# Filler matmuls in the routing phase, and later issue of the third expert's gate weights

A Trainium2 kernel in raw Bass, reviewed for correctness before it was run.

## The reference

~~~python
import jax, jax.numpy as jnp
from jax import lax
import numpy as np
D_MODEL = 1024
BATCH = 1
SEQ = 512
DEPTH = 1
DEC_BATCH = 8
DEC_SEQ = 4
PAST_LEN = 512
PAGE_SIZE = 128
HEAD_DIM = 64
ATTN_PATTERNS = ((128, 1), (512, 4), (2048, 16))
N_ATTN_GROUPS = len(ATTN_PATTERNS)
HEADS_PER_GROUP = 4
N_HEADS = N_ATTN_GROUPS * HEADS_PER_GROUP
ATTN_WIDTH = N_HEADS * HEAD_DIM
ATTN_MIX_WIDTH = HEADS_PER_GROUP * HEAD_DIM
ROT_DIM = HEAD_DIM // 4
ROPE_THETA = 500000.0
CONV_CH = D_MODEL // 2
CONV_WIDTH = 31
N_BRANCHES = 2
IN_WIDTH = 3 * ATTN_WIDTH + 2 * CONV_CH + N_BRANCHES * D_MODEL
N_EXPERT_GROUPS = 4
EXPERTS_PER_GROUP = 8
N_EXPERTS = N_EXPERT_GROUPS * EXPERTS_PER_GROUP
TOP_K = 2
D_EXPERT = D_MODEL // 2
MOE_BLOCK = 128
DN_ALPHA = (2 * DEPTH) ** 0.25
DN_BETA = (8 * DEPTH) ** -0.25
LN_EPS = 1e-5
SCALE = HEAD_DIM ** -0.5
NEG_INF = -1e30
kernel_name = "dilated_conv_hier_moe_decoder_step"
def layer_norm(x, g, b):
    xf = x.astype(jnp.float32)
    mu = jnp.mean(xf, -1, keepdims=True)
    var = jnp.mean(jnp.square(xf - mu), -1, keepdims=True)
    return ((xf - mu) * lax.rsqrt(var + LN_EPS) * g.astype(jnp.float32) + b.astype(jnp.float32)).astype(x.dtype)
def partial_rotary(x, pos):
    half = ROT_DIM // 2
    inv_freq = ROPE_THETA ** (-jnp.arange(half, dtype=jnp.float32) / half)
    ang = pos.astype(jnp.float32)[:, None] * inv_freq[None, :]
    cos, sin = jnp.cos(ang)[:, None, :], jnp.sin(ang)[:, None, :]
    xr = x[..., :ROT_DIM].astype(jnp.float32)
    x1, x2 = xr[..., :half], xr[..., half:]
    rot = jnp.concatenate([x1 * cos - x2 * sin, x2 * cos + x1 * sin], -1).astype(x.dtype)
    return jnp.concatenate([rot, x[..., ROT_DIM:]], -1)
def project_inputs(x, w_in, b_in, pos):
    z = x @ w_in + b_in
    sizes = [ATTN_WIDTH] * 3 + [CONV_CH, CONV_CH, N_BRANCHES * D_MODEL]
    q, k, v, ua, ub, gate_logits = jnp.split(z, np.cumsum(sizes)[:-1].tolist(), axis=-1)
    hs = x.shape[:-1] + (N_HEADS, HEAD_DIM)
    q = partial_rotary(q.reshape(hs), pos)
    k = partial_rotary(k.reshape(hs), pos)
    u = ua * jax.nn.sigmoid(ub)
    return q, k, v.reshape(hs), u, gate_logits
def masked_softmax_stats(s):
    m = jnp.max(s, -1, keepdims=True)
    p = jnp.exp(s - m)
    l = jnp.sum(p, -1, keepdims=True)
    return p / l, (m + jnp.log(l))[..., 0]
def dilated_group_prompt(q, k, v, dil, steps):
    B, S, H, E = q.shape
    L = S // dil
    nb = -(-L // steps)
    Lp = nb * steps
    def to_blocks(t):
        t = t.reshape(B, L, dil, H, E).transpose(0, 2, 1, 3, 4)
        t = jnp.pad(t, ((0, 0), (0, 0), (0, Lp - L), (0, 0), (0, 0)))
        return t.reshape(B, dil, nb, steps, H, E)
    qb, kb, vb = to_blocks(q), to_blocks(k), to_blocks(v)
    def with_prev(t):
        prev = jnp.pad(t[:, :, :-1], ((0, 0), (0, 0), (1, 0), (0, 0), (0, 0), (0, 0)))
        return jnp.concatenate([prev, t], axis=3)
    kw, vw = with_prev(kb), with_prev(vb)
    s = jnp.einsum('bdnqhe,bdnkhe->bdnhqk', qb, kw, preferred_element_type=jnp.float32) * SCALE
    qi = jnp.arange(steps)[:, None]
    kj = jnp.arange(2 * steps)[None, :]
    band = (kj >= qi) & (kj <= qi + steps)
    has_prev = (jnp.arange(nb) > 0)[:, None, None] | (kj >= steps)[None]
    mask = (band[None] & has_prev)[:, None]
    p, lse = masked_softmax_stats(jnp.where(mask, s, NEG_INF))
    o = jnp.einsum('bdnhqk,bdnkhe->bdnqhe', p, vw.astype(jnp.float32))
    o = o.reshape(B, dil, Lp, H, E)[:, :, :L].transpose(0, 2, 1, 3, 4).reshape(B, S, H, E)
    lse = jnp.swapaxes(lse, -1, -2).reshape(B, dil, Lp, H)[:, :, :L].transpose(0, 2, 1, 3).reshape(B, S, H)
    return o, lse
def dilated_group_sample(q, k, v, cache_kv, window, dil):
    steps = window // dil
    T = q.shape[1]
    Wb = cache_kv.shape[1]
    full = jnp.concatenate([cache_kv, jnp.stack([k, v], axis=2).astype(cache_kv.dtype)], axis=1)
    idx = Wb + jnp.arange(T)[:, None] - dil * jnp.arange(steps + 1)[None, :]
    valid = idx >= 0
    sel = full[:, jnp.maximum(idx, 0)]
    s = jnp.einsum('bthe,btkhe->bthk', q, sel[:, :, :, 0], preferred_element_type=jnp.float32) * SCALE
    p, lse = masked_softmax_stats(jnp.where(valid[:, None, :], s, NEG_INF))
    o = jnp.einsum('bthk,btkhe->bthe', p, sel[:, :, :, 1].astype(jnp.float32))
    keep = min(window, Wb + T)
    return o, lse, full[:, -keep:]
def combine_groups(outs, lses):
    o = jnp.stack(outs, axis=-3)
    lse = jnp.stack(lses, axis=-2)
    w = jax.nn.softmax(lse, axis=-2)
    mixed = jnp.sum(o * w[..., None], axis=-3)
    return mixed.reshape(mixed.shape[:-2] + (ATTN_MIX_WIDTH,))
def causal_depthwise(u_ext, w_dw, b_dw):
    out = lax.conv_general_dilated(u_ext, w_dw[:, None, :].astype(u_ext.dtype), (1,), 'VALID',
                                   dimension_numbers=('NWC', 'WIO', 'NWC'), feature_group_count=CONV_CH)
    return out + b_dw
def mix_prompt(x, w_in, b_in, w_dw, b_dw):
    S = x.shape[1]
    q, k, v, u, gate_logits = project_inputs(x, w_in, b_in, jnp.arange(S))
    outs, lses, kv_states = [], [], []
    for g, (window, dil) in enumerate(ATTN_PATTERNS):
        hs = slice(g * HEADS_PER_GROUP, (g + 1) * HEADS_PER_GROUP)
        o, lse = dilated_group_prompt(q[:, :, hs], k[:, :, hs], v[:, :, hs], dil, window // dil)
        outs.append(o)
        lses.append(lse)
        kv_states.append(jnp.stack([k[:, :, hs], v[:, :, hs]], axis=2)[:, -min(window, S):])
    attn = combine_groups(outs, lses).astype(x.dtype)
    conv = causal_depthwise(jnp.pad(u, ((0, 0), (CONV_WIDTH - 1, 0), (0, 0))), w_dw, b_dw)
    return attn, conv, gate_logits, kv_states, u[:, -(CONV_WIDTH - 1):]
def mix_sample(x, kv_caches, conv_state, w_in, b_in, w_dw, b_dw):
    T = x.shape[1]
    q, k, v, u, gate_logits = project_inputs(x, w_in, b_in, PAST_LEN + jnp.arange(T))
    outs, lses, kv_states = [], [], []
    for g, (window, dil) in enumerate(ATTN_PATTERNS):
        hs = slice(g * HEADS_PER_GROUP, (g + 1) * HEADS_PER_GROUP)
        o, lse, kv_new = dilated_group_sample(q[:, :, hs], k[:, :, hs], v[:, :, hs], kv_caches[g], window, dil)
        outs.append(o)
        lses.append(lse)
        kv_states.append(kv_new)
    attn = combine_groups(outs, lses).astype(x.dtype)
    u_ext = jnp.concatenate([conv_state.astype(u.dtype), u], axis=1)
    conv = causal_depthwise(u_ext, w_dw, b_dw)
    return attn, conv, gate_logits, kv_states, u_ext[:, -(CONV_WIDTH - 1):]
def hierarchical_moe(h, w_rg, b_rg, w_re, b_re, w_eg, w_eu, w_ed):
    xt = h.reshape(-1, D_MODEL)
    N = xt.shape[0]
    xf = xt.astype(jnp.float32)
    g_logits = xf @ w_rg.astype(jnp.float32) + b_rg.astype(jnp.float32)
    g_sel = jnp.argmax(g_logits, axis=-1)
    p_g = jnp.take_along_axis(jax.nn.softmax(g_logits, -1), g_sel[:, None], 1)
    e_logits = (xf @ w_re.astype(jnp.float32) + b_re.astype(jnp.float32)).reshape(N, N_EXPERT_GROUPS, EXPERTS_PER_GROUP)
    e_logits = jnp.take_along_axis(e_logits, g_sel[:, None, None], 1)[:, 0]
    top_v, top_i = lax.top_k(e_logits, TOP_K)
    gate = p_g * jax.nn.softmax(top_v, -1)
    expert = g_sel[:, None] * EXPERTS_PER_GROUP + top_i
    A = N * TOP_K
    e_flat = expert.reshape(A)
    order = jnp.argsort(e_flat)
    e_s = e_flat[order]
    tok_s = (jnp.arange(A) // TOP_K)[order]
    gate_s = gate.reshape(A)[order]
    counts = jnp.bincount(e_flat, length=N_EXPERTS)
    padded = ((counts + MOE_BLOCK - 1) // MOE_BLOCK) * MOE_BLOCK
    pad_end = jnp.cumsum(padded)
    pad_start = pad_end - padded
    start = jnp.cumsum(counts) - counts
    dest = pad_start[e_s] + jnp.arange(A) - start[e_s]
    n_blocks = -(-A // MOE_BLOCK) + N_EXPERTS
    rows = n_blocks * MOE_BLOCK
    buf = jnp.zeros((rows, D_MODEL), xt.dtype).at[dest].set(xt[tok_s])
    block_expert = jnp.minimum(jnp.searchsorted(pad_end, jnp.arange(n_blocks) * MOE_BLOCK, side='right'), N_EXPERTS - 1)
    def expert_block(args):
        xb, e = args
        return (jax.nn.silu(xb @ w_eg[e]) * (xb @ w_eu[e])) @ w_ed[e]
    yb = lax.map(expert_block, (buf.reshape(n_blocks, MOE_BLOCK, D_MODEL), block_expert)).reshape(rows, D_MODEL)
    y_rows = yb[dest] * gate_s[:, None].astype(yb.dtype)
    out = jnp.zeros((N, D_MODEL), yb.dtype).at[tok_s].add(y_rows)
    return out.reshape(h.shape)
def merge_and_channel_mix(x, attn, conv, gate_logits, conv_ln_g, conv_ln_b, w_conv_out, b_conv_out, w_attn_out,
                          w_o, ln1_g, ln1_b, w_rg, b_rg, w_re, b_re, w_eg, w_eu, w_ed, ln2_g, ln2_b):
    branch_c = jax.nn.silu(layer_norm(conv, conv_ln_g, conv_ln_b)) @ w_conv_out + b_conv_out
    branch_a = attn @ w_attn_out
    g_a, g_c = jnp.split(jax.nn.sigmoid(gate_logits), 2, axis=-1)
    y = (g_a * branch_a + g_c * branch_c) @ w_o
    h = layer_norm(DN_ALPHA * x + y, ln1_g, ln1_b)
    return layer_norm(DN_ALPHA * h + hierarchical_moe(h, w_rg, b_rg, w_re, b_re, w_eg, w_eu, w_ed), ln2_g, ln2_b)
def setup_inputs(seed: int = 0) -> dict:
    key = jax.random.key(seed)
    ks = jax.random.split(key, 32)
    def nrm(k, shape, scale=1.0):
        return scale * jax.random.normal(k, shape, jnp.float32)
    L = DEPTH
    wb = [min(w, PAST_LEN) for w, _ in ATTN_PATTERNS]
    kvs = (HEADS_PER_GROUP, HEAD_DIM)
    return {
        "x_prompt": nrm(ks[0], (BATCH, SEQ, D_MODEL)),
        "x_sample": nrm(ks[1], (DEC_BATCH, DEC_SEQ, D_MODEL)),
        "cache_kv_w128": nrm(ks[2], (L, DEC_BATCH, wb[0], 2) + kvs),
        "cache_kv_w512": nrm(ks[3], (L, DEC_BATCH, wb[1], 2) + kvs),
        "cache_kv_w2048": nrm(ks[4], (L, DEC_BATCH, wb[2], 2) + kvs),
        "state_conv": nrm(ks[5], (L, DEC_BATCH, CONV_WIDTH - 1, CONV_CH), 0.5),
        "w_in": nrm(ks[6], (L, D_MODEL, IN_WIDTH), D_MODEL ** -0.5),
        "b_in": nrm(ks[7], (L, IN_WIDTH), 0.01),
        "w_dw": nrm(ks[8], (L, CONV_WIDTH, CONV_CH), CONV_WIDTH ** -0.5),
        "b_dw": nrm(ks[9], (L, CONV_CH), 0.01),
        "conv_ln_g": 1.0 + nrm(ks[10], (L, CONV_CH), 0.01),
        "conv_ln_b": nrm(ks[11], (L, CONV_CH), 0.01),
        "w_conv_out": nrm(ks[12], (L, CONV_CH, D_MODEL), CONV_CH ** -0.5),
        "b_conv_out": nrm(ks[13], (L, D_MODEL), 0.01),
        "w_attn_out": nrm(ks[14], (L, ATTN_MIX_WIDTH, D_MODEL), ATTN_MIX_WIDTH ** -0.5),
        "w_o": nrm(ks[15], (L, D_MODEL, D_MODEL), DN_BETA * D_MODEL ** -0.5),
        "ln1_g": 1.0 + nrm(ks[16], (L, D_MODEL), 0.01),
        "ln1_b": nrm(ks[17], (L, D_MODEL), 0.01),
        "w_router_group": nrm(ks[18], (L, D_MODEL, N_EXPERT_GROUPS), D_MODEL ** -0.5),
        "b_router_group": nrm(ks[19], (L, N_EXPERT_GROUPS), 0.01),
        "w_router_expert": nrm(ks[20], (L, D_MODEL, N_EXPERTS), D_MODEL ** -0.5),
        "b_router_expert": nrm(ks[21], (L, N_EXPERTS), 0.01),
        "w_expert_gate": nrm(ks[22], (L, N_EXPERTS, D_MODEL, D_EXPERT), D_MODEL ** -0.5),
        "w_expert_up": nrm(ks[23], (L, N_EXPERTS, D_MODEL, D_EXPERT), D_MODEL ** -0.5),
        "w_expert_down": nrm(ks[24], (L, N_EXPERTS, D_EXPERT, D_MODEL), DN_BETA * D_EXPERT ** -0.5),
        "ln2_g": 1.0 + nrm(ks[25], (L, D_MODEL), 0.01),
        "ln2_b": nrm(ks[26], (L, D_MODEL), 0.01),
    }
def reference(x_prompt, x_sample, cache_kv_w128, cache_kv_w512, cache_kv_w2048, state_conv, w_in, b_in, w_dw,
              b_dw, conv_ln_g, conv_ln_b, w_conv_out, b_conv_out, w_attn_out, w_o, ln1_g, ln1_b, w_router_group,
              b_router_group, w_router_expert, b_router_expert, w_expert_gate, w_expert_up, w_expert_down,
              ln2_g, ln2_b):
    y_prompt, y_sample = x_prompt, x_sample
    kvp = [[], [], []]
    kvs = [[], [], []]
    convp, convs = [], []
    for l in range(DEPTH):
        tail = (conv_ln_g[l], conv_ln_b[l], w_conv_out[l], b_conv_out[l], w_attn_out[l], w_o[l], ln1_g[l], ln1_b[l],
                w_router_group[l], b_router_group[l], w_router_expert[l], b_router_expert[l], w_expert_gate[l],
                w_expert_up[l], w_expert_down[l], ln2_g[l], ln2_b[l])
        a, c, gl, kv_new, conv_new = mix_prompt(y_prompt, w_in[l], b_in[l], w_dw[l], b_dw[l])
        y_prompt = merge_and_channel_mix(y_prompt, a, c, gl, *tail)
        for g in range(N_ATTN_GROUPS):
            kvp[g].append(kv_new[g])
        convp.append(conv_new)
        caches = (cache_kv_w128[l], cache_kv_w512[l], cache_kv_w2048[l])
        a, c, gl, kv_new, conv_new = mix_sample(y_sample, caches, state_conv[l], w_in[l], b_in[l], w_dw[l], b_dw[l])
        y_sample = merge_and_channel_mix(y_sample, a, c, gl, *tail)
        for g in range(N_ATTN_GROUPS):
            kvs[g].append(kv_new[g])
        convs.append(conv_new)
    kv_w128_prompt = jnp.stack(kvp[0])
    kv_w512_prompt = jnp.stack(kvp[1])
    kv_w2048_prompt = jnp.stack(kvp[2])
    conv_prompt = jnp.stack(convp)
    kv_w128_sample = jnp.stack(kvs[0])
    kv_w512_sample = jnp.stack(kvs[1])
    kv_w2048_sample = jnp.stack(kvs[2])
    conv_sample = jnp.stack(convs)
    return (y_prompt, y_sample, kv_w128_prompt, kv_w512_prompt, kv_w2048_prompt, conv_prompt,
            kv_w128_sample, kv_w512_sample, kv_w2048_sample, conv_sample)
_drawn_inputs = setup_inputs
def setup_inputs(seed=0):
    import zlib
    import numpy as np
    out = dict(_drawn_inputs(seed))
    spreads = {}
    factors = {'b_in': 5.443,
     'b_dw': 5.793,
     'conv_ln_g': 8.0,
     'conv_ln_b': 8.0,
     'b_conv_out': 7.525,
     'ln1_g': 3.571,
     'b_router_group': 6.779,
     'b_router_expert': 8.0,
     'ln2_g': 5.565,
     'ln2_b': 5.604}
    for name, (base, spread) in spreads.items():
        noise = np.random.default_rng([zlib.crc32(name.encode()), seed]).standard_normal(out[name].shape)
        drawn = base * np.exp(spread * noise) if base else spread * noise
        out[name] = __import__('jax').numpy.asarray(drawn.astype(out[name].dtype))
    for name, factor in factors.items():
        out[name] = (out[name] * factor).astype(out[name].dtype)
    return out
~~~

## The kernel before

This version passed the check below.

Parts that the change does not touch are left out, as marked.

~~~python
from contextlib import ExitStack
import numpy as np
import concourse.bass as bass
from concourse import mybir
from concourse.alu_op_type import AluOpType as ALU
F32 = mybir.dt.float32
F32R = mybir.dt.float32r
BF16 = mybir.dt.bfloat16
I32 = mybir.dt.int32
ACT = mybir.ActivationFunctionType
AX_X = mybir.AxisListType.X
P = 128
D = 1024
KD = D // P
SEQ, NB, NT = 512, 8, 4
NS = NB * NT
N = SEQ + NS
HALF = N // 2
IN_W = 5376
MT = IN_W // P
Q0, K0, V0, UA0, UB0, G0 = 0, 6, 12, 18, 22, 26
CT = 4
CC = CT * P
TAPS = 31
PAD = TAPS - 1
HEADS, HD = 4, 64
WIN = (128, 512, 2048)
PAST = 512
ALPHA = 2 ** 0.25
EPS = 1e-5
SCALE = HD ** -0.5
NEG = -1e30
NGRP, NPER = 4, 8
NE = NGRP * NPER
FE = 512
KF = FE // P
BLK = 96
OVER = (2 * N) // BLK
NBLK = NE + OVER
LEVELS = (N - 1) // BLK
SLOTS = 3
BIG, REST = 64, 32
R, RB = REST, BLK // REST
GROUPS = P // REST
QD = D // GROUPS
LOOP = range(3, 27)
SLOT_USES = [len(range(s, NE, 3)) for s in range(3)]
OOB = 1 << 20
SMALL = 1
TILES = [(r * P, P) for r in range(SEQ // P)]
TILES.insert(SMALL, (SEQ, NS))
NTT = len(TILES)
SKEYS = 3 * P + 3 * NS
PKEYS = SEQ + 2 * P
def constants():
    half = HD // 8
    order = np.arange(SEQ).reshape(P, 4).T.ravel()
    pos = np.concatenate([order, np.tile(PAST + np.arange(NT), NB)]).astype(np.float32)
# ... lines 59 to 70 left out
    rows = np.tile(np.concatenate([np.arange(BLK), np.arange(NBLK), np.arange(NE)]).astype(np.float32), (P, 1))
# ... lines 72 to 89 left out
C_COS, C_SIN = 0, N
C_EYE = 2 * N
C_ROWS = C_EYE + 3 * P
NROWS = BLK + NBLK + NE + 2 * NTT
C_PM = C_ROWS + NROWS
C_SM = C_PM + 4 * SEQ + 2 * P
C_END = C_SM + SKEYS
def build(nc, a, o):
    y_prompt, y_sample, kv0p, kv1p, kv2p, conv_p, kv0s, kv1s, kv2s, conv_s = o
    h_dram = nc.dram_tensor("h_rows", [N, D], F32, kind="Internal").ap()
    y_dram = nc.dram_tensor("expert_rows", [N, D], F32, kind="Internal").ap()
# ... lines 101 to 107 left out
    with ExitStack() as ctx:
        def sb(name, cols, dt=F32, parts=P):
            return ctx.enter_context(nc.sbuf_tensor(name, [parts, cols], dt))
        def sem(name):
            return ctx.enter_context(nc.semaphore(name))
        with nc.sbuf_tensor("region_a", [P, 12288], F32) as ea, nc.sbuf_tensor("region_b", [P, 12288], F32) as eb, nc.sbuf_tensor("z_conv_gates", [P, (MT - V0 - 6) * N], F32) as z2, \
             nc.sbuf_tensor("x_columns", [P, KD * N], F32) as xt_t, nc.sbuf_tensor("scratch", [P, 3256], F32) as sc, \
             nc.sbuf_tensor("attn_columns", [P, 2 * N], F32) as at_t:
# ... lines 116 to 129 left out
        ps = ctx.enter_context(nc.psum_tensor("ps", [P, 8, 512], F32))
# ... lines 131 to 154 left out
        XQ, XK = 4, KD // 4
# ... lines 156 to 162 left out
        WHOLE = 4
# ... lines 164 to 182 left out
        onesm = sb("ones_mean", P)[:, :]
        onesb = sb("ones_count", P, BF16)[:, :]
        beforeb = sb("before_count", P, BF16)[:, :]
        nmx_p, l_p = small[:, 0:16], small[:, 16:32]
# ... lines 187 to 216 left out
        NK = 2 * NTT
# ... lines 218 to 227 left out
        COUNT_BANK = [0] * (NTT - 1) + [6]
        OUT_BANK = {0: 0, 2: 2, 3: 0, 4: 2}
        LAST_ORDER = [SMALL, *(t for t in range(NTT) if t != SMALL)]
# ... lines 231 to 300 left out
        over_chain = sem("over_chain")
        gathered = [sem(f"gathered{s}") for s in range(SLOTS)]
        scattered = [sem(f"scattered{s}") for s in range(SLOTS)]
        idx_set_e, xgt_sb, big_ps, rest_ps, big_act, rest_act, big_hid, rest_hid = (
# ... lines 305 to 317 left out
        U_PAIRS = [0, 2, 1, 3]
        U_TILES = [2 * pair + c for pair in U_PAIRS for c in range(2)]
# ... lines 320 to 337 left out
        STORES = 3 + 1 + NT + 3 * NT
        @block.sync
        def _(sp_e):
# ... lines 341 to 395 left out
            sp_e.dma_start(wco, a["w_conv_out"][0].rearrange("(k p) n -> p k n", p=P)).then_inc(wco_loaded, 16)
            sp_e.dma_start(wo, a["w_o"][0].rearrange("(k p) n -> p k n", p=P)).then_inc(wo_loaded, 16)
            def load_gates(e, s, c):
                sp_e.dma_start(gu_place[s][c], gu_d[bass.ds(2 * e + c, 1)].rearrange("o p x -> p (o x)")).then_inc(gu_loaded[s][c], 16)
            def load_down(e, s):
                sp_e.dma_start(dn_place[s][:, 0:2048], dn_d[bass.ds(e, 1), 0].rearrange("o p x -> p (o x)")).then_inc(dn_loaded[s], 16)
            load_gates(0, 0, 0)
            sp_e.wait_ge(at_sb, 4)
            for t in range(NTT):
                c0, n = TILES[t]
                if t == 0:
                    sp_e.dma_start(g1row, a["ln1_g"][0].partition_broadcast(P)).then_inc(rows1_loaded, 16)
                    sp_e.dma_start(b1row, a["ln1_b"][0].partition_broadcast(P)).then_inc(rows1_loaded, 16)
                    sp_e.dma_start(wrv[:, :, 0:4], a["w_router_group"][0].rearrange("(k p) n -> p k n", p=P)).then_inc(wr_loaded, 16)
                    sp_e.dma_start(wrv[:, :, 4:36], a["w_router_expert"][0].rearrange("(k p) n -> p k n", p=P)).then_inc(wr_loaded, 16)
                if t >= 2:
                    sp_e.wait_ge(y_used, t - 1)
                src = x_s if t == SMALL else x_p[:, c0 // P, :]
                sp_e.dma_start(xrow[0:n, t % 2, :], src).then_inc(xrow_loaded[t % 2], 16)
                if t == 1:
                    sp_e.wait_ge(merged, 6)
                    load_gates(0, 0, 1)
                    load_gates(1, 1, 0)
                    sp_e.wait_ge(merged, KD)
                    for s in range(2):
                        sp_e.wait_ge(krow_stored[s], 16 * 3)
                    load_down(0, 0)
                    load_down(1, 1)
            sp_e.wait_ge(y_ps, NTT)
            load_gates(2, 2, 0)
            sp_e.wait_ge(gathered[0], 16)
            load_down(2, 2)
            def following(e, s):
                sp_e.wait_ge(rest_ps, e + 1)
                load_gates(e + 3, s, 0)
                sp_e.wait_ge(dn_big_ps, e)
                load_down(e + 2, (s + 2) % SLOTS)
            sp_e.wait_ge(rest_ps, 1)
            load_gates(3, 0, 0)
            following(1, 1)
            following(2, 2)
            with sp_e.Fori(LOOP.start // 3, LOOP.stop // 3) as i:
                for s in range(SLOTS):
                    following(3 * i + s, s)
            following(27, 0)
            following(28, 1)
            sp_e.wait_ge(dn_big_ps, 29)
            load_down(31, 1)
            sp_e.wait_ge(rest_ps, NE - 1)
            sp_e.dma_start(g2row, a["ln2_g"][0].partition_broadcast(P)).then_inc(rows2_loaded, 16)
            sp_e.dma_start(b2row, a["ln2_b"][0].partition_broadcast(P)).then_inc(rows2_loaded, 16)
            sp_e.wait_ge(idx_set, 1)
            sp_e.wait_ge(dn_big_ps, NE)
            sp_e.wait_ge(over_set, 1)
            count = sp_e.value_load(over_i[0:1, OVER:OVER + 1], min_val=0, max_val=OVER)
            with sp_e.If(count > 0):
                with sp_e.Fori(0, count) as i:
                    e = sp_e.value_load(over_i[0:1, bass.ds(i, 1)], min_val=0, max_val=NE - 1)
                    for c in range(2):
                        sp_e.dma_start(gu_place[1][c], gu_d[bass.ds(2 * e + c, 1)].rearrange("o p x -> p (o x)")).then_inc(ov_load, 16)
# ... lines 456 to 469 left out
        def _(pe):
            def project(n, s, c, whole=True):
                pe.wait_ge(tile_free, n + 1)
                for half in range(2):
# ... lines 474 to 487 left out
            for i in range(10):
                pe.matmul(ps[:, 7, 0:P], onesm, onesm, start=True, stop=True)
            pe.wait_ge(tile_free, 2)
            for h in range(XQ):
                pe.wait_ge(x_loaded[h], 32)
                for n in range(2):
                    for half in range(2):
                        for k in range(XK * h, XK * (h + 1)):
                            last = pe.matmul(ps[:, 2 * n + half, 0:HALF], wring[:, 0, k, n * P:(n + 1) * P], xt[:, k, half * HALF:(half + 1) * HALF],
                                             start=k == 0, stop=k == KD - 1, skip_group_check=True)
                    if h == XQ - 1:
                        last.then_inc(tile_mm, 1)
# ... lines 500 to 509 left out
            def gate_quarter(q):
# ... lines 511 to 523 left out
                for k in range(4 * (q % 2), 4 * (q % 2) + 4):
                    if t < WHOLE:
                        last = pe.matmul(out, wring[:, ring, k, tile], xt[:, k, cols], start=k == 0, stop=k == KD - 1, skip_group_check=True)
                        continue
                    pe.matmul(out, gate_hi(t)[:, k, :], x_hi[:, k, cols], start=k == 0, stop=False, skip_group_check=True)
                    pe.matmul(out, gate_hi(t)[:, k, :], x_lo[:, k, cols], start=False, stop=False, skip_group_check=True)
                    last = pe.matmul(out, w_lo[:, ring, k, tile], x_hi[:, k, cols], start=False, stop=k == KD - 1, skip_group_check=True)
                if q % 2 == 1:
                    last.then_inc(gate_mm, 1)
# ... lines 533 to 540 left out
            def rotate(m):
# ... lines 542 to 545 left out
                for half in range(2):
                    last = pe.matmul(ps[:, 2 + 2 * (m % 2) + half, 0:HALF], rot, zqkv[:, m, half * HALF:(half + 1) * HALF],
                                     start=True, stop=True)
                last.then_inc(rot_ps, 1)
            def values_rows(m):
# ... lines 551 to 571 left out
            def cached_keys(i):
# ... lines 573 to 577 left out
                for tile in range(6):
# ... lines 579 to 584 left out
                    else:
                        w = 8
                    last = pe.matmul(ps[:, 5, c0:c0 + w], kc[:, b % 4, tile, hp, :], q, start=True, stop=True)
                if hp == 1:
                    last.then_inc(st_ps, 1)
            def new_keys(_):
                pe.wait_ge(k_sb, 6)
                for m in range(6):
                    last = pe.matmul(ps[0:NS, 6, m * 64:(m + 1) * 64], zqkv[:, K0 + m, SEQ:N],
                                     qbd[:, m, :, :].rearrange("p b j -> p (b j)"), start=True, stop=True)
                last.then_inc(st_ps, 1)
            def conv_mean(_):
# ... lines 597 to 624 left out
            def cached_values(i):
# ... lines 626 to 628 left out
                if b == 0:
                    for g in range(3):
                        pe.matmul(ps[:, 6 + hp, 0:64], skv[0:NS, g, 1, hp * P:(hp + 1) * P],
                                  stn_sb[0:NS, g * P + hp * 64:g * P + hp * 64 + 64], start=g == 0, stop=False,
                                  skip_group_check=True)
                if hp == 0:
                    pe.wait_ge(cache_loaded[b % 4], 16 * (b // 4 + 3))
                for tile in range(6):
                    g = (0, 1, 1, 1, 1, 2)[tile]
                    o0, w = (b * 8, 8) if g != 1 else (b * 8 + 2 * (tile - 1), 2)
                    last = pe.matmul(ps[:, 6 + hp, o0:o0 + w], vc[:, b % 4, tile, hp * P:(hp + 1) * P],
                                     st_sb[:, g * P + hp * 64 + o0:g * P + hp * 64 + o0 + w],
                                     start=False, stop=b == NB - 1, skip_group_check=True)
                if hp == 1:
                    last.then_inc(vs_used if b < NB - 1 else so_ps, 1)
            def scores(i):
# ... lines 645 to 651 left out
                for g in range(3):
                    for odd in range(2):
                        rows, bank = slice(64 * odd, 64 * odd + 64), 2 - 2 * odd
                        q = zqkv[rows, Q0 + 2 * g + hp, r * P:(r + 1) * P]
                        if g == 0:
                            pe.matmul(ps[:, bank, :], q, zqkv[rows, K0 + hp, 0:SEQ], start=True, stop=True)
                            continue
                        last = pe.matmul(ps[:, bank + 1, (g - 1) * P:g * P], q, zqkv[rows, K0 + 2 * g + hp, r * P:(r + 1) * P],
                                         start=True, stop=True)
                        if g == 2:
                            last.then_inc(qk_ps, 1)
# ... lines 663 to 712 left out
                        pe.matmul(ps[:, s + half, 0:HALF], wco[:, k, m * P:(m + 1) * P], acc[:, k, cols], start=k == 0, stop=k == CT - 1)
                    for k in range(2):
                        last = pe.matmul(ps[:, s + 2 + half, 0:HALF], wa[:, k, m * P:(m + 1) * P], at[:, k, cols], start=k == 0, stop=k == 1)
                last.then_inc(br_ps, 1)
            def turn_tile(t):
                c0, n = TILES[t]
                pe.wait_ge(hdone, t + 1)
                if t >= 1:
                    pe.wait_ge(ht_sb, t)
                for k in range(KD):
                    last = pe.transpose(ps[:, 4 + k // 4, (k % 4) * P:(k % 4) * P + n], hrow[0:n, t % 2, k * P:(k + 1) * P], eye[0:n, 0:n])
                last.then_inc(ht_ps, 1)
            def logit_tile(t):
                n = TILES[t][1]
                if t == 0:
                    pe.wait_ge(wr_loaded, 32)
                pe.wait_ge(ht_sb, t + 1)
                if t >= 2:
                    pe.wait_ge(lg_sb, t - 1)
                for k in range(KD):
                    last = pe.matmul(ps[0:n, 7 - t % 2, 0:36], hcol[:, k, 0:n], wrv[:, k, :], start=k == 0, stop=k == KD - 1)
                last.then_inc(lg_ps, 1)
            def counts(t):
                n = TILES[t][1]
                out = ps[:, COUNT_BANK[t], t * NE:(t + 1) * NE]
                for u in range(t):
                    m = TILES[u][1]
                    pe.matmul(out, onesb[0:m, :], mb[0:m, u, :], start=u == 0, stop=False)
                return pe.matmul(out, beforeb[0:n, :], mb[0:n, t, :], start=t == 0, stop=True)
            def listed(t):
                n = TILES[t][1]
                for k in range(2):
                    last = pe.matmul(ps[0:BLK, 1, 0:NE], ohr_f[0:n, k * NTT + t, :], ohn[0:n, k, t, :],
                                     start=t == 0 and k == 0, stop=t == NTT - 1 and k == 1)
                return last
            def rows_out(t, ks, halves=(0, 1)):
                c0, n = TILES[t]
                for half in halves:
                    out, cols = ps[0:n, OUT_BANK[t] + half, :], slice(half * 512, (half + 1) * 512)
                    for k in ks:
                        last = pe.matmul(out, gc[k][:, c0:c0 + n], wo[:, k, cols], start=k == 0, stop=k == KD - 1)
                return last
            def small_out():
                c0, n = TILES[SMALL]
                for k in range(KD):
                    for j in range(GROUPS):
                        last = pe.matmul(ps[j * R:(j + 1) * R, 6, 0:QD], gc[k][:, c0:c0 + n], wo[:, k, j * QD:(j + 1) * QD],
                                         start=k == 0, stop=k == KD - 1)
                return last
            pe.wait_ge(br_used, KD)
            pe.wait_ge(wo_loaded, 16)
            for k in range(KD - 2):
                pe.wait_ge(merged, k + 1)
                for t in (0, 2):
                    rows_out(t, [k])
            pe.wait_ge(merged, KD)
            rows_out(0, range(KD - 2, KD)).then_inc(y_ps, 1)
            small_out().then_inc(y_ps, 1)
            rows_out(2, range(KD - 2, KD)).then_inc(y_ps, 1)
            turn_tile(0)
            pe.wait_ge(y_used, 1)
            rows_out(3, range(KD), [0])
            logit_tile(0)
            turn_tile(1)
            rows_out(3, range(KD), [1]).then_inc(y_ps, 1)
            logit_tile(1)
            turn_tile(2)
            pe.wait_ge(y_used, 3)
            rows_out(4, range(KD), [0])
            logit_tile(2)
            turn_tile(3)
            rows_out(4, range(4), [1])
            logit_tile(3)
            rows_out(4, range(4, KD), [1]).then_inc(y_ps, 1)
            pe.wait_ge(y_used, 4)
            pe.wait_ge(mset, NTT - 1)
            for t in range(NTT - 1):
                last = counts(t)
            last.then_inc(cnt_ps, 1)
            turn_tile(4)
            logit_tile(4)
            pe.wait_ge(sel_set, 1)
            for t in range(NTT - 1):
                listed(t)
            pe.wait_ge(mset, NTT)
            counts(4).then_inc(cnt_ps, 1)
            for t, (c0, n) in enumerate(TILES):
                last = pe.matmul(ps[:, 0, NTT * NE:(NTT + 1) * NE], onesb[0:n, :], mb[0:n, t, :], start=t == 0, stop=t == NTT - 1)
            last.then_inc(cnt_ps, 1)
            pe.wait_ge(sel_set, 2)
            listed(4).then_inc(idx_ps, 1)
            pe.wait_ge(sel_set, 3)
            pe.wait_ge(rexp, 3)
            for k, (first, rows, times) in enumerate(((0, BIG, 2), (BIG, REST, GROUPS))):
                for i in range(NK):
                    n = TILES[i % NTT][1]
                    for j in range(times):
                        last = pe.matmul(gates_at[j * rows:(j + 1) * rows, k, :], ohr_f[0:n, i, first:first + rows],
                                         ohg[0:n, i // NTT, i % NTT, :], start=i == 0, stop=i == NK - 1)
            last.then_inc(idx_ps, 1)
            def gate_up_big(e, s, weights, ready):
                pe.wait_ge(xgt_sb, RB * e + RB - 1)
                if not (isinstance(e, int) and e == 0):
                    pe.wait_ge(big_hid, e)
                for c in range(2):
                    ready(c)
                    w = weights[c].rearrange("p (k h n) -> p k h n", k=4, h=2)
                    for k in range(4):
                        for half in range(2):
                            last = pe.matmul(ps[half * BIG:(half + 1) * BIG, 2, :], ecols_big[s][:, 4 * c + k, :], w[:, k, half, :],
                                             start=c + k == 0, stop=c + k == 4)
                last.then_inc(big_ps, 1)
            def gate_up_rest(e, s, weights):
                pe.wait_ge(xgt_sb, RB * e + RB)
                if not (isinstance(e, int) and e == 0):
                    pe.wait_ge(rest_hid, e)
                for c in range(2):
                    w = weights[c].rearrange("p (k h two n) -> p k h two n", k=4, h=2, two=2)
                    for k in range(4):
                        for j in range(GROUPS):
                            n0 = (j % 2) * P
# ... lines 834 to 838 left out
                pe.wait_ge(hcols_sb, e + 1)
                ready()
                if not (isinstance(e, int) and e == 0):
                    pe.wait_ge(yo_rest, e)
                for k in range(KF):
                    for j in range(GROUPS):
                        last = pe.matmul(ps[j * REST:(j + 1) * REST, 6, 0:256], hcols_rest[:, k, :], w[:, k, j * 256:(j + 1) * 256],
                                         start=k == 0, stop=k == KF - 1)
                last.then_inc(dn_rest_ps, 1)
                if not (isinstance(e, int) and e == 0):
                    pe.wait_ge(yo_big, e)
                for k in range(KF):
                    for half in range(2):
                        last = pe.matmul(ps[half * BIG:(half + 1) * BIG, 5, :], hcols_big[:, k, :], w[:, k, half * 512:(half + 1) * 512],
                                         start=k == 0, stop=k == KF - 1)
                last.then_inc(dn_big_ps, 1)
            def gates_of(e, s, rounds):
                gate_up_big(e, s, gu_place[s], lambda c: pe.wait_ge(gu_loaded[s][c], 16 * rounds))
                gate_up_rest(e, s, gu_place[s])
            def rows_of(e, s, rounds):
                down(e, dn_place[s], lambda: pe.wait_ge(dn_loaded[s], 32 * rounds))
            def expert(e, s, rounds):
                before_s = (s + 2) % SLOTS
                gates_of(e, s, rounds)
                rows_of(e - 1, before_s, rounds - (s == 0))
            def keep_running(n):
                for i in range(n):
                    pe.matmul(ps[:, 5, :].rearrange("p (a b) -> p a b", b=P), onesb, onesb.unsqueeze(1).broadcast_to([P, 4, P]), start=True, stop=True)
            pe.wait_ge(idx_set, 1)
            keep_running(20)
            gates_of(0, 0, 1)
            expert(1, 1, 1)
            expert(2, 2, 1)
            with pe.Fori(LOOP.start // 3, LOOP.stop // 3) as i:
                for s in range(SLOTS):
                    expert(3 * i + s, s, i + 1)
            for e in range(LOOP.stop, NE):
                expert(e, e % SLOTS, e // SLOTS + 1)
            rows_of(31, 1, 11)
            pe.wait_ge(over_set, 1)
            count = pe.value_load(over_i[0:1, OVER:OVER + 1], min_val=0, max_val=OVER)
            with pe.If(count > 0):
                for k, (first, rows, times) in enumerate(((0, BLK, 1), (0, BIG, 2), (BIG, REST, GROUPS))):
                    for i in range(NK):
                        n = TILES[i % NTT][1]
                        for j in range(times):
                            last = pe.matmul(over_at[j * rows:(j + 1) * rows, k, :], ohr_ov[0:n, i, first:first + rows],
                                             ohb[0:n, i, min(k, 1), :], start=i == 0, stop=i == NK - 1)
                last.then_inc(idx_ps, 1)
                with pe.Fori(0, count) as i:
                    pe.wait_ge(ov_load, 64 * i + 64)
                    gate_up_big(i + NE, 0, gu_place[1], lambda c: None)
                    gate_up_rest(i + NE, 0, gu_place[1])
                    down(i + NE, dn_place[1], lambda: None)
        @block.scalar
        def _(ac):
            ac.sem_inc(tile_free, 2)
            for h in range(XQ):
                ac.wait_ge(x_loaded[h], 32)
# ... lines 898 to 1030 left out
            ac.wait_ge(at_sb, 4)
            def load_gates(e, s):
                ac.dma_start(gu_place[s][1], gu_d[bass.ds(2 * e + 1, 1)].rearrange("o p x -> p (o x)")).then_inc(gu_loaded[s][1], 16)
            def load_down(e, s):
                ac.dma_start(dn_place[s][:, 2048:4096], dn_d[bass.ds(e, 1), 1].rearrange("o p x -> p (o x)")).then_inc(dn_loaded[s], 16)
            ac.wait_ge(merged, 6)
            load_gates(1, 1)
            ac.wait_ge(merged, KD)
            for s in range(2):
                ac.wait_ge(krow_stored[s], 16 * 3)
            load_down(0, 0)
            load_down(1, 1)
            def columns_out(t):
                c1, n1 = TILES[t]
                ac.wait_ge(ht_ps, t + 1)
                if t >= 1:
                    ac.wait_ge(lg_ps, t)
                ac.copy(hcol[:, :, 0:n1], ps[:, 4:6, :].rearrange("p b (k c) -> p (b k) c", k=4)[:, :, 0:n1]).then_inc(ht_sb, 1)
            def root(t):
                n = TILES[t][1]
                ac.wait_ge(hvar, t + 1)
                ac.activation(sd[t % 2][0:n], var_e[t % 2][0:n], ACT.Sqrt).then_inc(hsd, 1)
            root(0)
            root(1)
            columns_out(0)
            root(2)
            columns_out(1)
            root(3)
            columns_out(2)
            columns_out(3)
            root(4)
            columns_out(4)
            ac.wait_ge(y_ps, NTT)
            load_gates(2, 2)
            ac.wait_ge(rmax, 1)
            ac.activation(rt_g3, rt_g3, ACT.Exp).then_inc(rexp, 1)
            ac.wait_ge(rmax, 2)
            ac.activation(rt_d, rt_d, ACT.Exp).then_inc(rexp, 1)
            ac.wait_ge(cnt_ps, 3)
            ac.copy(cnt, ps[:, 0, NTT * NE:(NTT + 1) * NE]).then_inc(rexp, 1)
            ac.wait_ge(gathered[0], 16)
            load_down(2, 2)
            def silu_big(e):
                ac.wait_ge(big_ps, e + 1)
                if not (isinstance(e, int) and e == 0):
                    ac.wait_ge(big_hid, e)
                ac.activation(act_big, ps[:, 2, 0:256], ACT.Silu).then_inc(big_act, 1)
            def silu_rest(e):
                ac.wait_ge(rest_ps, e + 1)
                if not (isinstance(e, int) and e == 0):
                    ac.wait_ge(rest_hid, e)
                ac.activation(act_rest, ps[:, 3, 0:P], ACT.Silu).then_inc(rest_act, 1)
            def rows_back(e, s, before):
                ac.wait_ge(dn_big_ps, e + 1)
                if before is not None:
                    ac.wait_ge(scattered[s], 16 * before)
                ac.copy(yo[s][0:BIG, 0:512], ps[0:BIG, 5, :])
                ac.copy(yo[s][0:BIG, 512:1024], ps[BIG:P, 5, :]).then_inc(yo_big, 1)
            def expert(e, s, before, load=(True, True)):
                silu_big(e)
                silu_rest(e)
                if load[0]:
                    load_gates(e + 3, s)
                last_s = (s + 2) % SLOTS
                rows_back(e - 1, last_s, before)
                if load[1]:
                    load_down(e + 2, last_s)
            silu_big(0)
            silu_rest(0)
            load_gates(3, 0)
            expert(1, 1, None)
            expert(2, 2, None)
# ... lines 1103 to 1109 left out
            expert(28, 1, 9)
            expert(29, 2, 9, (False, True))
            expert(30, 0, 9, (False, False))
            expert(31, 1, 10, (False, False))
# ... lines 1114 to 1140 left out
        def _(ve):
# ... lines 1142 to 1227 left out
            def conv_mean(_):
# ... lines 1229 to 1231 left out
                for half, q0, q1 in ((0, 0, HALF // 4), (1, HALF // 4, P)):
                    n = 4 * (q1 - q0)
                    for c in range(CT):
                        ve.tensor_tensor(by_time[:, c, q0:q1, :], acc[:, c, 4 * q0:4 * q1].rearrange("p (q r) -> p q r", r=4),
                                         ps[:, 2 + half, 0:n].rearrange("p (q r) -> p q r", r=4), ALU.subtract).then_inc(cen_sb, 1)
                ve.tensor_tensor(cen[:, :, SEQ:N], acc[:, :, SEQ:N], ps[:, 3, HALF - NS:HALF].unsqueeze(1).broadcast_to([P, CT, NS]),
                                 ALU.subtract).then_inc(cen_sb, 1)
            def conv_var(_):
                ve.wait_ge(var_ps, 1)
                ve.tensor_scalar(rstd_c, rstd_c, EPS, None, ALU.add).then_inc(veps, 1)
            def conv_root(_):
# ... lines 1243 to 1245 left out
                ve.tensor_tensor(cen.rearrange("p c (h n) -> p c h n", h=2), cen.rearrange("p c (h n) -> p c h n", h=2),
                                 rstd_c.unsqueeze(1).broadcast_to([P, CT, 2, HALF]), ALU.mult).then_inc(cnorm, 1)
            def mask_max(i):
                r, s = i // 4, i % 4
# ... lines 1250 to 1331 left out
            def route_tile(t):
# ... lines 1333 to 1341 left out
                link(ve.tensor_tensor(em4[:, t], L32[:, t, :].rearrange("p (g e) -> p g e", g=NGRP),
                                      bc(rt_b4[:, t, :].unsqueeze(2), [P, NGRP, NPER]), ALU.add))
                for k in range(2):
                    v, e = v12[:, k, one], e12[:, k, one]
# ... lines 1346 to 1353 left out
            def rank_tiles(a, b, done):
                tiles, n = slice(a, b), b - a
                link(ve.tensor_tensor(ohn[:, :, tiles, :], oh[:, :, tiles, :],
                                      token[:, 0, tiles].unsqueeze(1).unsqueeze(3).broadcast_to([P, 2, n, NE]), ALU.mult))
                ve.wait_ge(cnt_ps, done)
                link(ve.tensor_tensor(prod[:, :, tiles, :], oh[:, :, tiles, :], ps[:, COUNT_BANK[a], a * NE:b * NE].rearrange("p (t e) -> p t e", e=NE)
                                      .unsqueeze(1).broadcast_to([P, 2, n, NE]), ALU.mult))
                link(ve.tensor_reduce(rk[:, :, tiles], prod[:, :, tiles, :], AX_X, ALU.add))
                for k in range(2):
                    last = ve.tensor_tensor(ohr_f[:, k * NTT + a:k * NTT + b, :], iota_r.unsqueeze(1).broadcast_to([P, n, BLK]),
                                            bc(rk[:, k, tiles].unsqueeze(2), [P, n, BLK]), ALU.is_equal)
                last.then_inc(sel_set, 1)
            def rows_listed(number, spare, dst):
# ... lines 1367 to 1382 left out
            S4, R5 = [P, NTT, NGRP], [P, NTT, BLK]
            ve.tensor_tensor(rt_g3, L4, bc(m1.unsqueeze(2), S4), ALU.subtract).then_inc(rmax, 1)
            ve.tensor_tensor(rt_d, v12[:, 1, :], v12[:, 0, :], ALU.subtract).then_inc(rmax, 1)
            ve.wait_ge(rexp, 1)
# ... lines 1387 to 1390 left out
            link(ve.tensor_tensor(gw[:, 1, :], gw[:, 0, :], rt_d, ALU.mult))
            ve.tensor_tensor(ohg, oh, gw.unsqueeze(3).to_broadcast([P, 2, NTT, NE]), ALU.mult).then_inc(sel_set, 1)
            def over_counts():
                ve.wait_ge(rexp, 3)
# ... lines 1395 to 1413 left out
            def over_blocks():
                link(ve.tensor_tensor(prod, oh, ovst.unsqueeze(1).unsqueeze(1).broadcast_to([P, 2, NTT, NE]), ALU.mult))
                link(ve.tensor_reduce(ok, prod, AX_X, ALU.add))
                link(ve.scalar_tensor_tensor(ok, qk, float(NE - 1), ok, ALU.add, ALU.add))
            okf, rkf = (x.rearrange("p k t -> p (k t)") for x in (ok, rk))
            B3 = [P, NK, OVER]
            def over_rows(k):
                ve.tensor_tensor(ohr_ov[:, k * NTT:(k + 1) * NTT, :], iota_r.unsqueeze(1).broadcast_to(R5),
                                 rk[:, k, :].unsqueeze(2).to_broadcast(R5), ALU.is_equal)
            def over_places():
                link(ve.tensor_tensor(ohb[:, :, 0, :], iota_b[:, NE:NBLK].unsqueeze(1).broadcast_to(B3),
                                      okf.unsqueeze(2).to_broadcast(B3), ALU.is_equal))
                link(ve.tensor_tensor(ohb[:, :, 1, :], ohb[:, :, 0, :], gw.rearrange("p k t -> p (k t)").unsqueeze(2).to_broadcast(B3), ALU.mult))
                for k in range(2):
                    rows = slice(k * NTT, (k + 1) * NTT)
                    link(ve.tensor_tensor(ohb[:, rows, 0, :], ohb[:, rows, 0, :], token[:, 0, :].unsqueeze(2).to_broadcast([P, NTT, OVER]), ALU.mult))
            def over_experts():
                link(ve.tensor_tensor(ov_le, oe.unsqueeze(1).broadcast_to([P, OVER, NE]),
                                      iota_b[:, 0:OVER].unsqueeze(2).to_broadcast([P, OVER, NE]), ALU.is_le))
                link(ve.tensor_reduce(ovf[:, 0:OVER], ov_le, AX_X, ALU.add))
                link(ve.tensor_scalar(ovf[:, 0:OVER], ovf[:, 0:OVER], float(NE - 1), None, ALU.min))
# ... lines 1435 to 1485 left out
            def expert(e, s, before, gathers):
                last_s, next_s = (s + 2) % SLOTS, (s + 1) % SLOTS
                multiply_big(e)
                if gathers is not None:
                    ve.wait_ge(gathered[next_s], 16 * gathers)
                    turn_rows(e + 1, next_s, 0)
                multiply_rest(e)
# ... lines 1493 to 1498 left out
                turn_hidden(e)
            ve.wait_ge(gathered[0], 16)
            for r in range(RB):
                turn_rows(0, 0, r)
# ... lines 1503 to 1527 left out
            with ve.If(count > 0):
                over_listed()
                with ve.Fori(0, count) as i:
                    ve.wait_ge(gathered[0], 16 * i + 16 * (SLOT_USES[0] + 1))
                    for r in range(RB):
                        turn_rows(i + NE, 0, r)
# ... lines 1534 to 1553 left out
        def _(po):
            po.memset(onesm[:, :], 1.0 / CC)
            po.memset(uext[:, :, 0:PAD], 0.0).then_inc(pads_set, 1)
            po.memset(onesb[:, :], 1.0)
            po.memset(wa_t[:, 0:384], 0.0).then_inc(qbd_zero, 1)
            po.memset(logits[:, :], 0.0)
# ... lines 1560 to 1632 left out
            for s in range(SLOTS):
                gather(s, slice(s, s + 1), gathered[s], None, None)
            def ahead(e, s):
                po.wait_ge(xgt_sb, RB * e + RB)
                if isinstance(e, int):
                    gather(s, slice(e + 3, e + 4), gathered[s], None, None)
                else:
                    gather(s, bass.ds(e + 3, 1), gathered[s], idx_set_e, 2 * e - 5)
            def back(e, s, value, landed):
                if landed is not None:
# ... lines 1643 to 1660 left out
            for s in range(SLOTS):
                po.wait_ge(gathered[s], 16 * SLOT_USES[s])
                po.wait_ge(scattered[s], 16 * SLOT_USES[s])
            po.wait_ge(xgt_sb, RB * NE)
            po.wait_ge(over_set, 1)
            count = po.value_load(over_i[0:1, OVER:OVER + 1], min_val=0, max_val=OVER)
            with po.If(count > 0):
                po.wait_ge(over_set, 2)
                with po.Fori(0, count) as i:
                    gather(0, bass.ds(i + NE, 1), gathered[0], idx_set_e, 2 * i + 2 * len(LOOP) + 1)
                    po.wait_ge(yo_big, i + NE + 1)
                    po.wait_ge(yo_rest, i + NE + 1)
# ... lines 1673 to 1681 left out
INPUTS = ['x_prompt', 'x_sample', 'cache_kv_w128', 'cache_kv_w512', 'cache_kv_w2048', 'state_conv', 'w_conv_out', 'w_attn_out', 'w_o',
          'ln1_g', 'ln1_b', 'w_router_group', 'b_router_group', 'w_router_expert', 'b_router_expert', 'ln2_g', 'ln2_b']
OUTPUTS = [(1, SEQ, D), (NB, NT, D), (1, 1, 128, 2, 4, 64), (1, 1, 512, 2, 4, 64), (1, 1, 512, 2, 4, 64), (1, 1, PAD, CC),
# ... lines 1685 to 1705 left out
def kernel(**inputs):
# ... lines 1707 to 1712 left out
    for name in [*INPUTS, "x_columns", "w_in_pairs", "columns", "state_columns", "cache_tiles", "gate_up_rows", "down_rows"]:
        arrays["in_" + name] = np.ascontiguousarray(inputs[name])
        args[name] = nc.dram_tensor("in_" + name, arrays["in_" + name].shape, F32, kind="ExternalInput").ap()
    arrays["in_constants"] = constants()
    args["constants"] = nc.dram_tensor("in_constants", arrays["in_constants"].shape, F32, kind="ExternalInput").ap()
    outs = [nc.dram_tensor(f"out_{i}", shape, F32, kind="ExternalOutput").ap() for i, shape in enumerate(OUTPUTS)]
# ... lines 1719 to 1722 left out
~~~

## The change

The change keeps TensorE active through the routing phase, so that its clock is already up when the expert matmuls begin. A new helper, `stay_busy`, multiplies constant ones into an unused part of a PSUM bank while PE would otherwise wait for routing results, and the later warm-up `keep_running` shrinks from 20 to 8. The gate weights of expert 2 are now requested only after the first row gather has landed, on both the sync and scalar queues, so that this bulk load does not compete with the gather.

~~~diff
--- before.py
+++ after.py
@@ -421,10 +421,10 @@
                         sp_e.wait_ge(krow_stored[s], 16 * 3)
                     load_down(0, 0)
                     load_down(1, 1)
             sp_e.wait_ge(y_ps, NTT)
+            sp_e.wait_ge(gathered[0], 16)
             load_gates(2, 2, 0)
-            sp_e.wait_ge(gathered[0], 16)
             load_down(2, 2)
             def following(e, s):
                 sp_e.wait_ge(rest_ps, e + 1)
                 load_gates(e + 3, s, 0)
@@ -738,8 +738,11 @@
                 for u in range(t):
                     m = TILES[u][1]
                     pe.matmul(out, onesb[0:m, :], mb[0:m, u, :], start=u == 0, stop=False)
                 return pe.matmul(out, beforeb[0:n, :], mb[0:n, t, :], start=t == 0, stop=True)
+            def stay_busy(n):
+                for i in range(n):
+                    pe.matmul(ps[:, 0, 256:512].rearrange("p (a b) -> p a b", b=P), onesb, onesb.unsqueeze(1).broadcast_to([P, 2, P]), start=True, stop=True)
             def listed(t):
                 n = TILES[t][1]
                 for k in range(2):
                     last = pe.matmul(ps[0:BLK, 1, 0:NE], ohr_f[0:n, k * NTT + t, :], ohn[0:n, k, t, :],
@@ -788,8 +791,9 @@
             pe.wait_ge(mset, NTT - 1)
             for t in range(NTT - 1):
                 last = counts(t)
             last.then_inc(cnt_ps, 1)
+            stay_busy(36)
             turn_tile(4)
             logit_tile(4)
             pe.wait_ge(sel_set, 1)
             for t in range(NTT - 1):
@@ -800,8 +804,9 @@
                 last = pe.matmul(ps[:, 0, NTT * NE:(NTT + 1) * NE], onesb[0:n, :], mb[0:n, t, :], start=t == 0, stop=t == NTT - 1)
             last.then_inc(cnt_ps, 1)
             pe.wait_ge(sel_set, 2)
             listed(4).then_inc(idx_ps, 1)
+            stay_busy(24)
             pe.wait_ge(sel_set, 3)
             pe.wait_ge(rexp, 3)
             for k, (first, rows, times) in enumerate(((0, BIG, 2), (BIG, REST, GROUPS))):
                 for i in range(NK):
@@ -864,9 +869,9 @@
             def keep_running(n):
                 for i in range(n):
                     pe.matmul(ps[:, 5, :].rearrange("p (a b) -> p a b", b=P), onesb, onesb.unsqueeze(1).broadcast_to([P, 4, P]), start=True, stop=True)
             pe.wait_ge(idx_set, 1)
-            keep_running(20)
+            keep_running(8)
             gates_of(0, 0, 1)
             expert(1, 1, 1)
             expert(2, 2, 1)
             with pe.Fori(LOOP.start // 3, LOOP.stop // 3) as i:
@@ -1060,16 +1065,16 @@
             columns_out(3)
             root(4)
             columns_out(4)
             ac.wait_ge(y_ps, NTT)
-            load_gates(2, 2)
             ac.wait_ge(rmax, 1)
             ac.activation(rt_g3, rt_g3, ACT.Exp).then_inc(rexp, 1)
             ac.wait_ge(rmax, 2)
             ac.activation(rt_d, rt_d, ACT.Exp).then_inc(rexp, 1)
             ac.wait_ge(cnt_ps, 3)
             ac.copy(cnt, ps[:, 0, NTT * NE:(NTT + 1) * NE]).then_inc(rexp, 1)
             ac.wait_ge(gathered[0], 16)
+            load_gates(2, 2)
             load_down(2, 2)
             def silu_big(e):
                 ac.wait_ge(big_ps, e + 1)
                 if not (isinstance(e, int) and e == 0):
~~~

## The check

The check is the build for the chip, then a run in the instruction-level simulator with its race detector on. The run must end, and the outputs must be finite and agree with the reference within bounds. The ways it can end:

A. it passes
B. a data race: two accesses to the same memory (SBUF, PSUM or DRAM) that nothing orders, a PSUM bank conflict among them
C. a semaphore race: a wait that different increments can meet, or an increment or clear that is not ordered with a wait and can change what the wait sees
D. deadlock or hang: instructions wait on each other for ever, whether the build finds the cycle, the simulator stops, or the run times out
E. NaN or inf turns up in an output or on the way
F. wrong values: finite, but they differ from the reference by more than the check allows
G. a read of memory that was never written or still holds another tile's data, or an access out of bounds
H. the build refuses the kernel: no space, an operand or instruction that the hardware rules do not allow, or a check of the builder such as low-precision accumulation
I. the chip stops the program with an error

## The review, before the run

**Deferred weight loads.** On sync, `wait_ge(gathered[0], 16)` now precedes `load_gates(2, 2, 0)`. On scalar, `load_gates(2, 2)` moves behind the same wait. The first gather depends on the routing indices, not on `gu_loaded[2]`, and both queues already had this wait before `load_down(2, 2)`. No cycle is added. The slot is written later than before, so its earlier users stay ordered by `y_ps`. Each queue still adds 16 to its own semaphore, `gu_loaded[2][0]` or `gu_loaded[2][1]`. `gates_of(2, 2, 1)` still waits for 16 on each. Safe.

**`keep_running(8)`.** It uses the same bank 5 and the same operands, only fewer times. Expert 0 is gated by `xgt_sb`, `gu_loaded` and program order, not by elapsed time. Safe.

**`stay_busy` shapes and values.** The output is 128 × 2 × 128 fp32, half a bank. The operands are the bf16 constants that `keep_running` and `counts` already use. Every result is 128, which is finite. Nothing visible reads columns 256:512 before they are rewritten. Safe.

**`stay_busy` columns and accumulation flags.** Bank 0 holds counts of tiles 0–3 in columns 0:128 (`t * NE`, NE = 32) and the totals in 160:192. Columns 256:512 do not overlap either. `start=True` clears written-bits over the bank but leaves the data. The count groups in bank 0 are closed by then, and the totals open with their own `start`. The old y tile 3 in bank 0 is released by `wait_ge(y_used, 4)`. Safe by address.

**`stay_busy(36)` against VectorE, by bank.** PE signals `last.then_inc(cnt_ps, 1)` after the counts of tiles 0–3 and goes straight into 36 matmuls that write bank 0. That same increment releases `rank_tiles`. Its product reads `ps[:, COUNT_BANK[a], a * NE:b * NE]`, which for a = 0, b = 4 is bank 0, columns 0:128, all partitions. PE next learns of that read at `pe.wait_ge(sel_set, 1)`, after `stay_busy(36)`, `turn_tile(4)` and `logit_tile(4)`. Nothing orders the read with the filler writes. The 36 matmuls of 256 columns last about 4 µs warm and 8 µs cold, a wide window for the read.

Disjoint columns do not help. The Trainium skill's PSUM page says that two engines on one bank and 32-partition quadrant collide whatever the addresses, and that the guard must be by bank. Here all four quadrants are shared.

**`stay_busy(24)` against ScalarE, by bank.** The totals raise `cnt_ps` to 3, which releases `ac.copy(cnt, ps[:, 0, NTT * NE:(NTT + 1) * NE])`, a bank 0 read. PE then waits only for `sel_set` 2, a VectorE signal, runs `listed(4)` in bank 1, and writes bank 0 again 24 times. The copy's own signal is the third `rexp`. PE waits for that at `pe.wait_ge(rexp, 3)`, after the filler. This is a second unordered pair.

**What the old code did.** The totals in bank 0 came after `sel_set` 1, so after VectorE's read. `COUNT_BANK` puts tile 4's counts in bank 6, so VectorE reads them there while PE writes totals in bank 0. The old version thus kept PE off a bank being read, and the new helper breaks that twice.

**Least trusted place:** the bank index 0 in `stay_busy`, first at the 36-matmul call. A bank with no pending reader, or waits for `sel_set` 1 and `rexp` 3 before the two calls, would close both pairs. The remaining doubt is whether the detector judges by address only.

A 9%, B 84%, C 1%, D 1%, E 1%, F 2%, G 1%, H 1%, I 0%

Forecast: B

## The result

The version failed with a data race.

~~~text
PsumBankConflict: PSUM bank conflict (core 0): DVE READ(ps) and the earlier PE WRITE(ps) both use PSUM bank 0, partitions 0-31, and nothing orders them: the earlier instruction is PE instruction #2700 and engine DVE is only synchronized with PE instructions through #2664. Two engines may not access one 2048-byte PSUM bank within the same 32-partition quadrant at the same time, reads included and whether or not their bytes overlap (here partitions 0-127 on PE and 0-127 on DVE): the bank is one single-ported RAM per partition and the hardware does not arbitrate. On trn2 the NEFF runs to completion and NRT reports TRAINIUM_NC_ERROR_TYPE_PSUM_COLLISION (NRT_EXEC_COMPLETED_WITH_ERR, code 1004), a colliding read can return corrupted data and a colliding Activation or DVE write is mostly dropped; measured for every pairing of a PE write, an Activation read or write and a DVE read or write in one block, clean across quadrants and across banks. Order the two with a semaphore wait, or put them on different banks. (neuron-cc's scheduler fences such pairs, in a pass concourse does not run; Tile serializes the accesses to each PSUM bank.)
Prior Instruction I-2750 :  PE Matmult out=[dt.float32@ps_set+256:[[4096, 128], [1, 256]]] in=[dt.bfloat16@ones_count_set:[[128, 128], [0, 2], [1, 128]], dt.bfloat16@ones_count_set:[[128, 128], [1, 128]]] start_tensor_calc=True stop_tensor_calc=True tile_size=(128, 128) tile_position=(0, 0) 
Current Instruction I-5445 : DVE TensorTensor wait:S[cnt_ps]>=1 out=[dt.float32@w_attn_set+320:[[2048, 128], [160, 2], [1, 128]]] in=[dt.float32@w_attn_set:[[2048, 128], [160, 2], [1, 128]], dt.float32@ps_set:[[4096, 128], [0, 2], [1, 128]]] op=AluOpType.mult  update:S[dve_chain]++1
~~~

## The repair

A later version passed the same check. Against the failing version:

~~~diff
--- before.py
+++ after.py
@@ -733,21 +733,21 @@
                     last = pe.matmul(ps[0:n, 7 - t % 2, 0:36], hcol[:, k, 0:n], wrv[:, k, :], start=k == 0, stop=k == KD - 1)
                 last.then_inc(lg_ps, 1)
             def counts(t):
                 n = TILES[t][1]
                 out = ps[:, COUNT_BANK[t], t * NE:(t + 1) * NE]
                 for u in range(t):
                     m = TILES[u][1]
                     pe.matmul(out, onesb[0:m, :], mb[0:m, u, :], start=u == 0, stop=False)
                 return pe.matmul(out, beforeb[0:n, :], mb[0:n, t, :], start=t == 0, stop=True)
-            def stay_busy(n):
+            def stay_busy(bank, n):
                 for i in range(n):
-                    pe.matmul(ps[:, 0, 256:512].rearrange("p (a b) -> p a b", b=P), onesb, onesb.unsqueeze(1).broadcast_to([P, 2, P]), start=True, stop=True)
+                    pe.matmul(ps[:, bank, 256:512].rearrange("p (a b) -> p a b", b=P), onesb, onesb.unsqueeze(1).broadcast_to([P, 2, P]), start=True, stop=True)
             def listed(t):
                 n = TILES[t][1]
                 for k in range(2):
                     last = pe.matmul(ps[0:BLK, 1, 0:NE], ohr_f[0:n, k * NTT + t, :], ohn[0:n, k, t, :],
                                      start=t == 0 and k == 0, stop=t == NTT - 1 and k == 1)
                 return last
             def rows_out(t, ks, halves=(0, 1)):
                 c0, n = TILES[t]
                 for half in halves:
@@ -786,32 +786,33 @@
             turn_tile(3)
             rows_out(4, range(4), [1])
             logit_tile(3)
             rows_out(4, range(4, KD), [1]).then_inc(y_ps, 1)
             pe.wait_ge(y_used, 4)
             pe.wait_ge(mset, NTT - 1)
             for t in range(NTT - 1):
                 last = counts(t)
             last.then_inc(cnt_ps, 1)
-            stay_busy(36)
+            stay_busy(1, 36)
             turn_tile(4)
             logit_tile(4)
             pe.wait_ge(sel_set, 1)
             for t in range(NTT - 1):
                 listed(t)
             pe.wait_ge(mset, NTT)
             counts(4).then_inc(cnt_ps, 1)
             for t, (c0, n) in enumerate(TILES):
                 last = pe.matmul(ps[:, 0, NTT * NE:(NTT + 1) * NE], onesb[0:n, :], mb[0:n, t, :], start=t == 0, stop=t == NTT - 1)
             last.then_inc(cnt_ps, 1)
             pe.wait_ge(sel_set, 2)
             listed(4).then_inc(idx_ps, 1)
-            stay_busy(24)
+            pe.wait_ge(y_used, NTT)
+            stay_busy(2, 24)
             pe.wait_ge(sel_set, 3)
             pe.wait_ge(rexp, 3)
             for k, (first, rows, times) in enumerate(((0, BIG, 2), (BIG, REST, GROUPS))):
                 for i in range(NK):
                     n = TILES[i % NTT][1]
                     for j in range(times):
                         last = pe.matmul(gates_at[j * rows:(j + 1) * rows, k, :], ohr_f[0:n, i, first:first + rows],
                                          ohg[0:n, i // NTT, i % NTT, :], start=i == 0, stop=i == NK - 1)
             last.then_inc(idx_ps, 1)
~~~

## Why

**The fault.** `stay_busy` writes `ps[:, 0, 256:512]`. It is first called directly after `last.then_inc(cnt_ps, 1)`, the increment that lets VectorE read bank 0. The columns are free, but the bank is not.

**Order of events on PE.** The counts of tiles 0 to 3 are written to bank 0, because `COUNT_BANK` is 0 for every tile but the last. The last of those matmuls raises `cnt_ps` to 1. The 36 filler matmuls follow with no wait between. PE's next wait on a signal that `rank_tiles` raises is `pe.wait_ge(sel_set, 1)`, which comes later, after `turn_tile(4)` and `logit_tile(4)`.

**Order of events on VectorE.** `rank_tiles` waits for `cnt_ps` and multiplies `oh` by `ps[:, COUNT_BANK[a], a * NE:b * NE]`. The tool's instruction matches it. It waits for `S[cnt_ps]>=1` and reads 128 PSUM columns from `ps_set`, which is 4 tiles of 32. It writes with a step of 160, which is 5 tiles of 32. So a = 0 and b = 4, and the bank is 0.

**The numbers in the message.** DVE is synchronized with PE through #2664, and the conflicting write is #2700. The difference is 36, the argument of `stay_busy(36)`. If #2664 is the matmul that raised `cnt_ps`, the fillers are #2665 to #2700 and the reported write is the last of them. Its output `ps_set+256` is the filler's first column. The read covers columns 0 to 127 and the write 256 to 511, so no byte is shared. The message says that overlap does not matter.

**A second pair, by reading only.** After the totals raise `cnt_ps` to 3, ScalarE copies columns 160:192 of bank 0 and signals through `rexp`. `stay_busy(24)` writes bank 0 before PE reaches `pe.wait_ge(rexp, 3)`. `sel_set` 2 comes from VectorE. No printed line makes VectorE wait for that copy before it, but some VectorE lines are left out. The check stopped at the first pair, so this one was never reported.

**What the repair does.** `stay_busy` takes the bank as an argument and keeps the same columns, so the bank is what matters.

- `stay_busy(1, 36)` writes bank 1. Tile 3's second half was there, and `pe.wait_ge(y_used, 4)` stands before the call. The next printed use of bank 1 is `listed`, on PE itself and later in program order.
- `stay_busy(2, 24)` writes bank 2. Bank 1 would not serve here, because `listed(4).then_inc(idx_ps, 1)` has just signalled that its result may be read, and PE has not waited for that read. Bank 2 held half of tile 4's output rows, and the added `pe.wait_ge(y_used, NTT)` orders the filler after those are read. The next printed writer of bank 2 is `gate_up_big`, again PE.

This is a cure. Each filler now writes a bank with no outstanding reader, and the order rests on semaphores or on PE's program order.

**Unrelated lines.** The later `load_gates(2, 2, 0)` and `load_gates(2, 2)`, and `keep_running(8)`, are not touched by the repair, and the repaired version passed with them.

**Not settled.** No run shows whether the second call alone would have failed. The instructions that raise `y_used` are in left-out lines. Their meaning is inferred from the existing waits on it.

## On a chip

Yes, harm is likely on a chip: the Trainium skill's PSUM page says a TensorE write and a VectorE read in one bank and quadrant at the same time collide even at disjoint columns, the run ends with status 1004, and colliding reads mostly return wrong data. Here the data read are the token counts that give the ranks, and the fillers start right after the increment that releases the read. No chip run is shown.

## The review in hindsight

The review was right in both letter and place. The deciding step was to leave the column argument, which it had just closed with "Safe by address", and ask the same question by bank. It then looked for PE's next wait on the reader and found it only at `pe.wait_ge(sel_set, 1)`, after the filler. The tool names that pair.

It took a = 0 and b = 4 for `rank_tiles` although the call is in left-out lines. The instruction's 128-column read and 160-element step confirm it.

The second pair, with ScalarE's copy, is confirmed by no run. The review called it unordered without noting that left-out VectorE lines could bear on `sel_set` 2. The repair moved that call to another bank as well.

Of its two suggested cures, the repair took the free bank. It adds one thing the review did not name: bank 2 had held tile 4's rows, and the repair puts `pe.wait_ge(y_used, NTT)` before the filler. No run shows whether that wait was needed. The other cure, waiting for `sel_set` 1 and `rexp` 3 first, is not run.

## What to carry to other kernels

When filler or warm-up matmuls are added, choose their PSUM bank as carefully as that of real work: unused columns in a bank do not make it free. For each call, look at every semaphore raised before it, not just the last, list the reads and writes these release on other engines that PE has not yet waited for, and check that none of them is in the filler's bank and quadrants. If the chosen bank held earlier results, the filler must be ordered by a wait after every read of them.
